# A change to a kernel

A Trainium2 kernel in raw Bass. Each change is traced through the code before it is run; then its result is given, and at the end why.

## The inputs

From the reference program:

~~~python
D_MODEL = 1024
BATCH = 1
SEQ = 512
DEPTH = 4
N_MIXERS = 3
N_A_LAYERS = (DEPTH + 2) // 3
N_B_LAYERS = (DEPTH + 1) // 3
N_C_LAYERS = DEPTH // 3
NORM_EPS = 1e-6
NEG_BIG = -1e30
LB_FLOOR = 1e-30
A_WIDTH = D_MODEL
A_HEAD_DIM = 128
A_HEADS = A_WIDTH // A_HEAD_DIM
A_CHUNK = 64
B_HEAD_DIM = 64
B_HEADS = D_MODEL // B_HEAD_DIM
B_WIDTH = B_HEADS * B_HEAD_DIM
DILATED_GROUPS = ((128, 1), (512, 4), (2048, 16))
B_N_GROUPS = len(DILATED_GROUPS)
ALIBI_MAX_EXP = 8.0
C_WIDTH = D_MODEL
C_CHUNK = 128
C_GROUPS = 8
C_GROUP_DIM = C_WIDTH // C_GROUPS
kernel_name = 'hybrid_hgrn2_dilated_gmlp'
_drawn_inputs = setup_inputs
def setup_inputs(seed: int = 0) -> dict:
    key = jax.random.key(seed)
    ks = jax.random.split(key, 16)
    nrm = jax.random.normal
    f32 = jnp.float32
    return {
        'x': nrm(ks[0], (BATCH, SEQ, D_MODEL), f32),
        'norm_w': 1.0 + 0.02 * nrm(ks[1], (DEPTH, D_MODEL), f32),
        'a_w_in': nrm(ks[2], (N_A_LAYERS, D_MODEL, 4 * A_WIDTH), f32) * D_MODEL ** -0.5,
        'a_lower_bounds': 0.1 * nrm(ks[3], (N_A_LAYERS, A_WIDTH), f32),
        'a_o_norm_w': 1.0 + 0.02 * nrm(ks[4], (N_A_LAYERS, A_HEAD_DIM), f32),
        'a_w_out': nrm(ks[5], (N_A_LAYERS, A_WIDTH, D_MODEL), f32) * A_WIDTH ** -0.5,
        'b_w_in': nrm(ks[6], (N_B_LAYERS, D_MODEL, (3 * B_N_GROUPS + 1) * B_WIDTH), f32) * D_MODEL ** -0.5,
        'b_q_norm_w': 1.0 + 0.02 * nrm(ks[7], (N_B_LAYERS, B_N_GROUPS, B_HEAD_DIM), f32),
        'b_k_norm_w': 1.0 + 0.02 * nrm(ks[8], (N_B_LAYERS, B_N_GROUPS, B_HEAD_DIM), f32),
        'b_w_out': nrm(ks[9], (N_B_LAYERS, B_WIDTH, D_MODEL), f32) * B_WIDTH ** -0.5,
        'c_w_in': nrm(ks[10], (N_C_LAYERS, D_MODEL, 3 * C_WIDTH), f32) * D_MODEL ** -0.5,
        'c_v_norm_w': 1.0 + 0.02 * nrm(ks[11], (N_C_LAYERS, C_WIDTH), f32),
        'c_v_norm_b': 0.02 * nrm(ks[12], (N_C_LAYERS, C_WIDTH), f32),
        'c_w_s': nrm(ks[13], (N_C_LAYERS, C_GROUPS, C_CHUNK, C_CHUNK), f32) * C_CHUNK ** -0.5,
        'c_b_s': 1.0 + 0.1 * nrm(ks[14], (N_C_LAYERS, C_GROUPS, C_CHUNK), f32),
        'c_w_out': nrm(ks[15], (N_C_LAYERS, C_WIDTH, D_MODEL), f32) * C_WIDTH ** -0.5,
    }
def setup_inputs(seed=0):
    import zlib
    import numpy as np
    out = dict(_drawn_inputs(seed))
    spreads = {}
    factors = {'a_lower_bounds': 8.0,
     'a_o_norm_w': 3.845,
     'b_q_norm_w': 8.0,
     'b_k_norm_w': 8.0,
     'c_v_norm_w': 8.0,
     'c_v_norm_b': 8.0}
    for name, (base, spread) in spreads.items():
        noise = np.random.default_rng([zlib.crc32(name.encode()), seed]).standard_normal(out[name].shape)
        drawn = base * np.exp(spread * noise) if base else spread * noise
        out[name] = __import__('jax').numpy.asarray(drawn.astype(out[name].dtype))
    for name, factor in factors.items():
        out[name] = (out[name] * factor).astype(out[name].dtype)
    return out
~~~

## The kernel

This version passes the check below. Parts that the changes do not touch are left out, as marked.

~~~python
from contextlib import ExitStack
import numpy as np
import concourse.bass as bass
from concourse import mybir
F32 = mybir.dt.float32
F32R = mybir.dt.float32r
U8 = mybir.dt.uint8
ALU = mybir.AluOpType
ACT = mybir.ActivationFunctionType
AX = mybir.AxisListType.X
P = 128
D = 1024
S = 512
KT = D // P
TT = S // P
HEADS = D // P
# ... lines 17 to 21 left out
A_PARTS = (1, 0, 2, 3)
B_PARTS = (0, 1, 3, 4, 5, 6, 7, 8, 2, 9)
A_CHUNKS, B_CHUNKS, OUT_CHUNKS = len(A_PARTS), len(B_PARTS), 8
# ... lines 25 to 33 left out
QUADS = (2, 8, 32)
G_STEPS = 2 + len(QUADS)
KEPT = 2 + 3 * len(QUADS)
# ... lines 37 to 39 left out
GELU_SCALE = 2 * (2 / np.pi) ** 0.5
# ... lines 41 to 48 left out
LAYER_IN = (HEADS * A_CHUNKS, HEADS * B_CHUNKS, C_V_CHUNKS + C_UG_CHUNKS, HEADS * A_CHUNKS)
IN0 = [sum(LAYER_IN[:n]) + OUT_CHUNKS * n for n in range(4)]
# ... lines 51 to 53 left out
def a_ring(par, c):
    return c // 2 * HALF + c % 2
def a_last_ring(par, c):
# ... lines 57 to 86 left out
    before = np.where(j >= i, j - i - P, MASKED)
# ... lines 88 to 96 left out
def build(nc, x, norm_w, a_w_in, a_lower_bounds, a_o_norm_w, a_w_out, b_w_in, b_q_norm_w, b_k_norm_w,
# ... lines 98 to 104 left out
    with ctx:
# ... lines 106 to 117 left out
        eps = sb("eps", [P, 1])
# ... lines 119 to 146 left out
        a_ss, at = carve(at, 3, TT)
# ... lines 148 to 192 left out
        scores2 = ctx.enter_context(nc.psum_tensor("scores2", [P, 2 * S], F32))
# ... lines 194 to 229 left out
        acc_ready = sem("acc_ready")
# ... lines 231 to 245 left out
        sd_done = sem("sd_done")
# ... lines 247 to 254 left out
        rs_done = sem("rs_done")
        o_ready = sem("o_ready")
        sq_done = sem("sq_done")
        oms_done = sem("oms_done")
        oroot_done = sem("oroot_done")
        on_done = sem("on_done")
        oT_ready = sem("oT_ready")
# ... lines 262 to 323 left out
        def static(v):
            return isinstance(v, int)
# ... lines 326 to 338 left out
        def h_part(buf, n, t, half):
            ks = slice(half * 4, half * 4 + 4)
# ... lines 341 to 367 left out
        def _(sp):
# ... lines 369 to 379 left out
            def load_layer(n, w, parts):
                per = len(parts)
# ... lines 382 to 397 left out
            for n in range(layers):
# ... lines 399 to 408 left out
                if n == 2:
# ... lines 410 to 412 left out
                    sp.dma_start(c_bs, c_b_s[0:1].to_broadcast([P, HEADS, P])).then_inc(s_cvec, 16)
# ... lines 414 to 422 left out
        def _(pool):
# ... lines 424 to 434 left out
            def layer_a(idx):
                H0 = HEADS * idx
# ... lines 437 to 461 left out
        def _(pe):
# ... lines 463 to 492 left out
            def wide(n, k, tiles):
                pe.wait_ge(y_lo, KT * n + k + 1)
                if k == 0:
                    pe.wait_ge(lo_done, OUT0[n] + 4)
                for t in tiles:
                    last = token_step(wide_bank(n, t)[:], None, k, t)
                    if k == KT - 1:
                        last.then_inc(out_ready, 1)
# ... lines 501 to 511 left out
            def lead_in(n):
                if n:
                    transpose_x(n, 2)
                for c in range(2):
                    if n % 3 == 0:
# ... lines 517 to 519 left out
                        pe.wait_ge(lo_done, IN0[n] + c + 1)
# ... lines 521 to 533 left out
            def v_unit(n, p, t):
                u = 4 * p + t
                bank = v_bank(u)
                if p == 0:
                    pe.wait_ge(lo_done, IN0[n] + 2)
# ... lines 539 to 541 left out
                elif u >= 4:
# ... lines 543 to 545 left out
                last.then_inc(acc_ready, 1)
            def layer_a(n, idx):
                H0 = HEADS * idx
                def body(j, par, proj, mix, end):
                    i = j * 2 + par
                    h = i + (H0 - 1)
                    prev = 1 - par
                    later = not static(h) or h > H0
                    def turn_v():
                        pe.wait_ge(v_act, h + 1)
                        if later:
# ... lines 557 to 561 left out
                    def scores(g):
                        bank = score[g]
                        pe.wait_ge(qk_lo_done, h + 1)
                        if later:
                            if g == 0:
                                pe.wait_ge(st_step, h * 3)
                            pe.wait_ge(sd_done, h * KEPT)
                        cols, to = (slice(0, S), bank[:]) if g == 0 else (slice(S, S + 256), bank[:, 0:256])
                        nc.tensor.matmul(to, ones_sq, qk_hi[:, cols], start=True, stop=False)
                        last = nc.tensor.matmul(to, ones_sq, qk_lo[:, cols], start=False, stop=True)
                        last.then_inc(g_ready, 1)
                    def quad_scores(r):
# ... lines 574 to 580 stand in the diff
                            last = nc.tensor.matmul(scores2[:, t * 256:t * 256 + 192], a_k[:, prev, tile], of,
                                                    start=True, stop=True)
                        last.then_inc(g_ready, 1)
                    def turn_k():
                        pe.wait_ge(keys_moved, h * LEVELS + LEVELS)
                        if later:
                            pe.wait_ge(kT_done, h)
                        for t in range(TT - 1):
# ... lines 589 to 591 left out
                    def states():
                        pe.wait_ge(kT_done, h + 1)
                        pe.wait_ge(vT_done, h + 1)
                        pe.wait_ge(sd_done, h * KEPT + KEPT)
# ... lines 596 to 599 left out
                    def values():
                        pe.wait_ge(sd_done, h * KEPT + KEPT)
                        pe.wait_ge(st_step, h * 3 + 3)
                        if later:
# ... lines 604 to 610 left out
                        last.then_inc(o_ready, 1)
                    def turn_o():
# ... lines 613 to 617 left out
                        last.then_inc(oT_ready, 1)
                    def bank_free(c):
                        first = static(i) and i == 0
                        if c == 0 and not first:
                            pe.wait_ge(v_act, i + H0)
                        if c == 1 and not first:
                            pe.wait_ge(gate_done, i + H0)
                        if c == 2:
                            pe.wait_ge(f_act, i + (H0 + 1))
                        if c == 3:
                            pe.wait_ge(q_done, i + (H0 + 1))
                    last_proj = static(i) and i == HEADS - 1
                    def gate_bank(*ks):
                        for k in ks:
                            if k == 0:
                                pe.wait_ge(lo_done, chunk(IN0[n], len(A_PARTS), HEADS // 2 - 1, 1, 3) + 1)
                                pe.wait_ge(q_done, H0 + HEADS)
                            last = feature_step(acc[1][:], a_last_ring(1, 3), k)
                            if k < KT - 1:
# ... lines 637 to 648 stand in the diff
                    if mix and not proj:
# ... lines 650 to 668 stand in the diff
                    if mix:
                        for g in range(2):
                            steps[g] = [lambda g=g: scores(g)]
                        steps[1].append(turn_v)
                        for r, at in ((0, 4), (1, 11), (2, 17)):
                            steps[at] = [lambda r=r: quad_scores(r)]
# ... lines 675 to 680 stand in the diff
                        for k in (KT - 3, KT - 2):
                            steps[3].append(lambda k=k: wide(n, k, (2, 3)))
                    for ks in range(len(A_PARTS) * KT):
                        c, k = divmod(ks, KT)
                        if proj and static(i) and i == 0 and c < 2:
                            last = feature_step(acc[c][:, 256:S], a_ring(par, c), k, slice(256, S))
                            if k == KT - 1:
                                last.then_inc(acc_ready, 1)
                        elif proj and not (last_proj and c == 3):
                            if k == 0:
                                pe.wait_ge(lo_done, chunk(IN0[n], len(A_PARTS), j, par, c) + 1)
                                bank_free(c)
                            last = feature_step(acc[c % 2][:], a_ring(par, c), k)
                            if k == KT - 1:
                                last.then_inc(acc_ready, 1)
                        for step in steps.get(ks, ()):
                            step()
                iterations(pe, body, peeled=1)
            def layer_b(n):
                def body(j, par, proj, mix, end):
# ... lines 701 to 703 left out
                    later = not static(h) or h > 0
                    def turn_qk(b, h=h, later=later):
# ... lines 706 to 712 left out
                        elif later:
                            pe.wait_ge((w_copied, w_diff)[b], h)
                        for t in range(TT):
                            of = b_raw[:, g * 4 + t, part * P:(part + 1) * P] if b < 6 else b_vf[:, t * P:(t + 1) * P]
                            last = nc.tensor.transpose(turn[b % 2][:, t * P:(t + 1) * P], of, ident[:])
# ... lines 718 to 783 left out
                    def first_half(*ks):
                        for k in ks:
                            if k == 0:
                                pe.wait_ge(vf_done, h + 1)
                                pe.wait_ge(bgate_done, h + 1)
                            wide(n, k, (0, 1))
# ... lines 790 to 823 left out
                    steps = {}
# ... lines 825 to 867 left out
            def layer_c(n):
# ... lines 869 to 890 left out
                for p in range(LAYER_IN[n] // 2):
                    if p < 4:
                        pe.wait_ge(lo_done, IN0[n] + 2 * p + 2)
# ... lines 894 to 900 left out
                    for c in range(2):
                        pe.wait_ge(lo_done, IN0[n] + 2 * p + c + 1)
# ... lines 903 to 910 left out
                        last.then_inc(acc_ready, 1)
# ... lines 912 to 929 left out
        def _(act):
            def split_hi(slot, landed_at, ring, n):
                act.wait_ge(raw_landed[slot], landed_at)
                nc.scalar.activation(w_hi[:, ring], raw[:, slot], ACT.Copy).then_inc(hi_done, 1)
            def split_chunks(n0, per, j, par, chunks, ring):
                for c in chunks:
                    slot, at = landed(n0, per, j, par, c)
                    split_hi(slot, at, ring(par, c), None)
# ... lines 938 to 940 left out
            def split_out(n, chunks):
                for c in chunks:
                    at = OUT0[n] + c
                    split_hi(at % RAW, 16 * (at // RAW + 1), OUT_RING[c], None)
# ... lines 945 to 948 left out
            def square(n, t):
# ... lines 950 to 958 left out
                nc.scalar.activation(stat[:, 4 + t:5 + t], stat[:, t:t + 1], ACT.Sqrt, scale=1.0 / D,
                                     bias=eps[:]).then_inc(root_done, 1)
# ... lines 961 to 996 left out
            def split_y(n, k):
                act.wait_ge(y_done, KT * n + k + 1)
                nc.scalar.activation(op_hi[:, k], y[:, k], ACT.Copy).then_inc(y_hi, 1)
            def output_chunks(n):
                act.wait_ge(out_ready, OUT_UNITS * n + WIDE)
                split_out(n, (7,))
                if n + 1 < layers:
                    split_first(n + 1, (0, 1))
            def layer_a(n, idx):
                H0, A0, per = HEADS * idx, ACC0[n], len(A_PARTS)
                def body(j, par, proj, mix, end):
                    i = j * 2 + par
                    h = i + (H0 - 1)
                    later = not static(h) or h > H0
                    def gate_sigmoid():
                        act.wait_ge(acc_ready, i * 4 + A0)
# ... lines 1013 to 1015 left out
                    def freed_y(*ks):
                        for k in ks:
                            act.wait_ge(h_free, (KT - 1) * (2 * idx) + k + 1)
                            split_y(n, k)
                    if mix and proj:
                        gate_sigmoid()
                    if mix:
                        act.wait_ge(vT_ready, h + 1)
                        if later:
# ... lines 1025 to 1036 stand in the diff
                        if static(i) and i == 0:
                            if n:
                                act.wait_ge(out_ready, OUT_UNITS * n)
                        else:
                            act.wait_ge(acc_ready, i * 4 + A0)
                        ring = a_last_ring if static(i) and i == HEADS - 1 else a_ring
                        split_chunks(IN0[n], per, j, par, (2, 3), ring)
                        act.wait_ge(acc_ready, i * 4 + (A0 + 1))
                        if not (static(i) and i < 2):
                            act.wait_ge(g_ready, i * G_STEPS + G_STEPS * (H0 - 1))
                        if not (static(i) and i + H0 == 0):
# ... lines 1048 to 1064 stand in the diff
                            act.wait_ge(g_ready, i * G_STEPS + (G_STEPS * (H0 - 1) + 2))
                        nc.scalar.activation(qk_hi, a_qk, ACT.Copy).then_inc(qk_hi_done, 1)
                    if proj:
                        act.wait_ge(acc_ready, i * 4 + (A0 + 3))
# ... lines 1069 to 1085 stand in the diff
                def body(j, par, proj, mix, end):
                    i = j * 2 + par
                    h = i - 1
                    later = not static(h) or h > 0
                    prev = 1 - par
                    def qk_out(b, h=h, later=later):
                        act.wait_ge(qkT_ready, h * B_TURNS + (b + 1))
                        if later:
# ... lines 1094 to 1096 left out
                        of, to = turn[b % 2][:], b_qk[:, b]
                        if g == 0:
                            of, to = by_residue(turn[b % 2]), by_token(to)
                        nc.scalar.activation(to, of, ACT.Copy, scale=vec[:, col:col + 1]).then_inc(qkT_done, 1)
                    def v_out():
                        act.wait_ge(qkT_ready, h * B_TURNS + B_TURNS)
                        if later:
# ... lines 1104 to 1106 left out
                    def exps(w, units):
                        act.wait_ge(m_done, h * B_SLOTS + (w + 1))
                        if later:
                            act.wait_ge(l_done, h * B_SLOTS + (w + 1 - B_SLOTS))
                        for k in units:
                            u = 2 * w + k
                            for e in range(2):
                                p = b_s[w % 2][:, k, e, keys_from(u):]
                                nc.scalar.activation(p, p, ACT.Exp, bias=b_m[:, 2 * u + e:2 * u + e + 1],
                                                     accum_out=b_l[:, 2 * u + e:2 * u + e + 1]).then_inc(e_done, 1)
                    def p_out(w):
                        act.wait_ge(pT_ready, h * 8 + (2 * w + 1))
                        if w or later:
# ... lines 1120 to 1132 left out
                    def weight():
                        act.wait_ge(w_diff, h + 1)
                        nc.scalar.activation(b_w, b_w, ACT.Sigmoid, scale=-1.0).then_inc(w_sig, 1)
# ... lines 1136 to 1145 left out
                    def unit(u):
                        bank = acc[u % 2]
                        act.wait_ge(acc_ready, i * B_BANKS + (B0 + u + 1))
# ... lines 1149 to 1156 left out
                    def group0_v():
                        act.wait_ge(acc_ready, i * B_BANKS + (B0 + B_UNITS + 1))
# ... lines 1159 to 1161 left out
                    def gate():
                        act.wait_ge(acc_ready, i * B_BANKS + (B0 + B_UNITS + 2))
                        if not (static(i) and i < 2):
                            act.wait_ge(bg_done, i - 1)
                        nc.scalar.activation(by_token(b_g[:, par]), by_residue(acc[1]), ACT.Copy).then_inc(bgate_done, 1)
                    def roots():
# ... lines 1168 to 1170 left out
                        nc.scalar.activation(b_rs, b_ss, ACT.Sqrt, scale=1.0 / 64, bias=eps[:]).then_inc(broot_done, 1)
                    def chunks(cs, free):
                        if free is not None:
                            act.wait_ge(acc_ready, i * B_BANKS + (B0 + free))
                        split_chunks(IN0[n], per, j, par, cs, b_ring)
                    def freed_y(k):
                        act.wait_ge(h_free, KT + k)
                        split_y(n, k)
# ... lines 1179 to 1205 left out
                    def next_chunk(c):
                        act.wait_ge(acc_ready, i * B_BANKS + (B0 + 8))
# ... lines 1208 to 1212 left out
                    if proj:
# ... lines 1214 to 1226 left out
                        if static(i) and i == HEADS - 1:
                            plan.append((98.2, lambda: act.wait_ge(acc_ready, i * B_BANKS + (B0 + B_UNITS))))
# ... lines 1229 to 1254 left out
            def layer_c(n):
# ... lines 1256 to 1262 left out
                def gelu(u, bank, width):
# ... lines 1264 to 1267 left out
                    nc.scalar.activation(c_z[:, u % 2, 0:width], c_z[:, u % 2, 0:width], ACT.Sigmoid,
                                         scale=GELU_SCALE).then_inc(sig_done, 1)
                for p in range(LAYER_IN[n] // 2):
# ... lines 1271 to 1289 left out
                    if p == 4:
                        for t in range(TT):
                            act.wait_ge(cms_done, t + 1)
                            nc.scalar.activation(c_mv[:, t, 2:3], c_mv[:, t, 1:2], ACT.Sqrt,
                                                 bias=eps[:]).then_inc(croot_done, 1)
# ... lines 1295 to 1321 left out
        def _(dve):
# ... lines 1323 to 1328 left out
            def split_lo_out(n, c):
                split_lo((OUT0[n] + c) % RAW, OUT_RING[c], OUT0[n] + c)
            def split_lo_first(n, c):
                split_lo((IN0[n] + c) % RAW, first_ring(c), IN0[n] + c)
            def scale(n, t):
# ... lines 1334 to 1360 left out
            def split_y(n, k):
                dve.wait_ge(y_hi, KT * n + k + 1)
                nc.vector.tensor_tensor(op_lo[:, k], y[:, k], op_hi[:, k].bitcast(F32),
                                        ALU.subtract).then_inc(y_lo, 1)
            def residual(n):
                def add(u):
                    if u < WIDE:
                        t, cols, of = u, slice(0, 512), wide_bank(n, u)[:]
                    else:
                        b, t = NARROW[u - WIDE]
                        cols, of = slice(512 + b * 256, 768 + b * 256), acc[u % 2][:, 0:256]
                    dve.wait_ge(out_ready, OUT_UNITS * n + u + 1)
                    nc.vector.tensor_tensor(xt[:, t, cols], xt[:, t, cols], of, ALU.add).then_inc(x_new, 1)
# ... lines 1374 to 1392 left out
            def bounds():
                steps = [0]
                def step(ins):
                    steps[0] += 1
                    ins.then_inc(bound_step, 1)
                    dve.wait_ge(bound_step, steps[0])
# ... lines 1399 to 1418 left out
            def layer_a(n, idx):
                H0 = HEADS * idx
# ... lines 1421 to 1424 left out
                def body(j, par, proj, mix, end):
# ... lines 1426 to 1428 left out
                    later = not static(h) or h > H0
                    def gate():
                        dve.wait_ge(g_act, h + 1)
                        nc.vector.tensor_tensor(a_gate[:, prev], acc[1][:], a_sig[:, 1], ALU.mult).then_inc(gate_done, 1)
                    def forget():
                        dve.wait_ge(f_act, i + (H0 + 1))
# ... lines 1435 to 1437 left out
                        dve.wait_ge(kf_done, i + (H0 + 1))
                    def decays(which):
                        for s in which:
# ... lines 1441 to 1445 left out
                            dve.wait_ge(t_step, i * LEVELS + (LEVELS * H0 + s + 1))
                    def query():
                        dve.wait_ge(q_act, i + (H0 + 1))
                        nc.vector.tensor_tensor(a_q[:, par], acc[1][:], a_sig[:, 0], ALU.mult).then_inc(q_done, 1)
                    def products():
                        q, k = a_q[:, par], a_k[:, par]
                        dve.wait_ge(q_done, i + (H0 + 1))
                        if not (static(i) and i + H0 == 0):
                            dve.wait_ge(qk_lo_done, i + H0)
                        nc.vector.tensor_tensor(a_qk[:, 0:S], q, k, ALU.mult)
                        nc.vector.tensor_tensor(q, q, a_t[:, par, 0:S], ALU.mult).then_inc(qf_done, 1)
                    def pair_products():
                        q, k = a_q[:, par], a_k[:, par]
                        dve.wait_ge(qf_done, i + (H0 + 1))
# ... lines 1460 to 1462 left out
                    def split_products():
                        dve.wait_ge(qk_hi_done, i + (H0 + 1))
                        nc.vector.tensor_tensor(qk_lo, a_qk, qk_hi.bitcast(F32), ALU.subtract).then_inc(qk_lo_done, 1)
                    def taken(g):
                        dve.wait_ge(g_ready, h * G_STEPS + (g + 1))
                    def move_queries(n):
                        m = 1 << n
                        nb = S // (2 * m)
                        start = 2 * S - 2 * S // m
                        decay = a_t[:, prev, start:start + 2 * nb].rearrange("p (b u) -> p b u", u=2)[:, :, 0]
                        q = a_q[:, prev].rearrange("p (b u m) -> p b u m", u=2, m=m)[:, :, 1, :]
                        nc.vector.tensor_tensor(q, q, decay.unsqueeze(2).to_broadcast([P, nb, m]),
                                                ALU.mult).then_inc(queries_moved, 1)
                    def moved(n):
                        dve.wait_ge(queries_moved, h * LEVELS + n)
                    def kept(count):
                        dve.wait_ge(sd_done, h * KEPT + count)
                    def far_queries(r):
                        m = QUADS[r]
                        nb = S // (4 * m)
                        start = 2 * S - 2 * S // m
                        decay = a_t[:, prev, start:start + 4 * nb].rearrange("p (b u) -> p b u", u=4)
                        q = a_q[:, prev].rearrange("p (b u m) -> p b u m", u=4, m=m)
                        far = a_far[:, prev].rearrange("p (b u m) -> p b u m", u=4, m=m)
                        moved(2 * r + 1)
                        nc.vector.tensor_tensor(far[:, :, 2:4], q[:, :, 2:4],
                                                decay[:, :, 1:3].unsqueeze(3).to_broadcast([P, nb, 2, m]),
                                                ALU.mult).then_inc(far_done, 1)
                    def farthest_queries(r):
                        m = QUADS[r]
                        nb = S // (4 * m)
                        start = 2 * S - 2 * S // m
                        decay = a_t[:, prev, start:start + 4 * nb].rearrange("p (b u) -> p b u", u=4)
                        far = a_far[:, prev].rearrange("p (b u m) -> p b u m", u=4, m=m)
                        dve.wait_ge(far_done, h * 6 + 2 * r + 1)
                        nc.vector.tensor_tensor(far[:, :, 1], far[:, :, 3],
                                                decay[:, :, 1].unsqueeze(2).to_broadcast([P, nb, m]),
                                                ALU.mult).then_inc(far_done, 1)
                    def keep_own():
                        mask = a_mask[:, 0:P].unsqueeze(1).to_broadcast([P, TT, P])
                        nc.vector.copy_predicated(a_sd, mask, score[0].rearrange("p (t c) -> p t c", t=TT)).then_inc(sd_done, 1)
                    def keep_pairs():
                        to = a_sd.rearrange("p t (b u) -> p t b u", u=2)[:, :, :, 1]
                        mask = a_mask[:, P:P + 64].unsqueeze(1).to_broadcast([P, TT, 64])
                        nc.vector.copy_predicated(to, mask, score[1][:, 0:256].rearrange("p (t b) -> p t b", t=TT)).then_inc(sd_done, 1)
                    def keep_quad(r, back):
# ... lines 1509 to 1511 left out
                        of = scores2[:].rearrange("p (t c) -> p t c", c=256)[:, :, 0:192]
                        of = of.rearrange("p t (x b c) -> p t x b c", x=2, b=nb)
                        of = (of[:, :, 0], of[:, :, 1, :, m:], of[:, :, 1, :, 0:m])[back - 1]
                        at = P + 64 + QUAD_MASK * r + (0, 96, 160)[back - 1]
                        wide = 4 * m - back * m
                        mask = a_mask[:, at:at + nb * wide].rearrange("p (b c) -> p b c", b=nb)
                        nc.vector.copy_predicated(to, mask.unsqueeze(1).to_broadcast([P, TT, nb, wide]),
                                                  of).then_inc(sd_done, 1)
                    def carry():
                        dve.wait_ge(kv_ready, h + 1)
                        if later:
                            dve.wait_ge(o_ready, h)
                        nc.vector.tensor_copy(a_st[:, 0], score[0][:, 0:P]).then_inc(st_step, 1)
                        for t in (1, 2):
                            dve.wait_ge(st_step, h * 3 + t)
                            decay = a_t[:, prev, 2 * S - 8 + t:2 * S - 7 + t]
# ... lines 1528 to 1541 stand in the diff
                    def into_y():
# ... lines 1543 to 1549 stand in the diff
                        if later:
                            dve.wait_ge(o_ready, h)
                        taken(0)
                        far_queries(0)
                        keep_own()
                        taken(1)
# ... lines 1556 to 1570 stand in the diff
                            kept(2 + 3 * r)
                            move_queries(2 * r + 1)
                            keep_quad(r, 1)
                            moved(2 * r + 2)
                            kept(3 + 3 * r)
                            move_queries(2 * r + 2)
                            keep_quad(r, 2)
                            kept(4 + 3 * r)
                            if r + 1 < len(QUADS):
                                far_queries(r + 1)
# ... lines 1581 to 1593 stand in the diff
                            if r == 2:
                                if not mix:
                                    query()
# ... lines 1597 to 1607 stand in the diff
                    if proj:
                        pair_products()
                    if mix:
                        carry()
# ... lines 1612 to 1624 stand in the diff
                dve.wait_ge(s_dist, 16)
                def body(j, par, proj, mix, end):
                    i = j * 2 + par
                    h = i - 1
                    prev = 1 - par
                    later = not static(h) or h > 0
                    def unit(u):
                        bank = acc[u % 2]
                        dve.wait_ge(u_act, i * 12 + (u + 1))
                        if mix and u % 4 == 0:
# ... lines 1635 to 1648 left out
                    def bias(w):
                        stream = w // 2
                        to_s = b_s[w % 2]
                        if w > 1 or later:
                            dve.wait_ge(pT_ready, h * 8 + 2 * (w - 1))
                        for e in range(2):
                            dve.wait_ge(s_ready, h * 8 + (2 * w + e + 1))
                            for g in (1, 2) if stream else (0,):
# ... lines 1657 to 1659 left out
                                of = score[e][:].rearrange("p (k c) -> p k c", k=2)
                                if w == 0:
                                    nc.vector.scalar_tensor_tensor(to_s[:, 0, e, P:], dist[:, P:], ratio, of[:, 0, P:],
# ... lines 1663 to 1670 left out
                    def peak(w):
                        of = b_s[w % 2]
# ... lines 1673 to 1680 left out
                    def normalise(w):
                        of, p = slice(4 * w, 4 * w + 4), b_s[w % 2]
                        dve.wait_ge(e_done, h * 16 + (4 * w + 4))
                        nc.vector.reciprocal(b_rl[:, of], b_l[:, of]).then_inc(l_done, 1)
# ... lines 1685 to 1719 left out
                    def gate():
                        dve.wait_ge(sg_done, h + 1)
                        nc.vector.tensor_tensor(b_sg, b_sg, b_g[:, prev], ALU.mult).then_inc(bg_done, 1)
                    def into_y():
                        dve.wait_ge(mg_sub, h + 1)
                        dve.wait_ge(w_sig, h + 1)
                        nc.vector.tensor_tensor(b_d, b_d, b_w, ALU.mult).then_inc(mg_mul, 1)
                        dve.wait_ge(mg_mul, h + 1)
                        nc.vector.tensor_tensor(b_d, b_d, b_t, ALU.add).then_inc(mg_add, 1)
                        dve.wait_ge(mg_add, h + 1)
                        dve.wait_ge(bg_done, h + 1)
                        nc.vector.tensor_tensor(y[:, h], b_d, b_sg, ALU.mult).then_inc(y_done, 1)
# ... lines 1732 to 1920 left out
~~~

## The check

Each version is built for the chip and then run in the instruction-level simulator with its race detector on. The run must end, and the outputs must be finite and agree with the reference within bounds. A version can fail by a data race, a semaphore race, a deadlock, NaN or inf, wrong values, a read of memory that it has not written, or a refusal by the build. The simulator fills memory that was never written with NaN and refuses most reads of bytes that still belong to an earlier tile.

## Change 1, to the kernel above

~~~diff
--- before.py
+++ after.py
@@ -574,7 +574,8 @@
                         m = QUADS[r]
                         pe.wait_ge(far_done, h * 6 + 2 * r + 2)
                         pe.wait_ge(keys_moved, h * LEVELS + 2 * r + 1)
-                        pe.wait_ge(sd_done, h * KEPT + 2 + 3 * r)
+                        if r or later:
+                            pe.wait_ge(sd_done, h * KEPT + (2 + 3 * r if r else 0))
                         for t in range(TT):
                             tile = slice(t * P, (t + 1) * P)
                             of = a_qq[:, prev, :, tile].rearrange("p x (h c) -> p x h c", c=4 * m)[:, :, :, m:]
@@ -637,12 +638,16 @@
                                 last.then_inc(h_free, 1)
                             else:
                                 last.then_inc(acc_ready, 1)
-                    def first_half(*ks):
+                    def first_tile(*ks):
                         for k in ks:
                             if k == 0:
                                 pe.wait_ge(v_act, h + 1)
+                            wide(n, k, (0,))
+                    def second_tile(*ks):
+                        for k in ks:
+                            if k == 0:
                                 pe.wait_ge(gate_done, h + 1)
-                            wide(n, k, (0, 1))
+                            wide(n, k, (1,))
                     def second_half(*ks):
                         for k in ks:
                             wide(n, k, (2, 3))
@@ -650,19 +655,26 @@
                         scores(0)
                         scores(1)
                         turn_v()
+                        gate_bank(3, 4, 5, 6, 7)
+                        quad_scores(0)
+                        first_tile(0, 1)
+                        second_tile(0, 1)
+                        first_tile(2)
+                        quad_scores(1)
+                        second_tile(2)
                         turn_o()
-                        quad_scores(0)
-                        gate_bank(0, 1, 2, 3, 4)
-                        quad_scores(1)
-                        gate_bank(5, 6, 7)
+                        first_tile(3)
+                        second_tile(3)
                         quad_scores(2)
-                        first_half(0, 1)
+                        first_tile(4)
+                        second_tile(4)
                         turn_k()
-                        first_half(2, 3)
+                        first_tile(5)
+                        second_tile(5)
                         states()
-                        first_half(4, 5)
+                        first_tile(6)
+                        second_tile(6)
                         values()
-                        first_half(6)
                         second_half(0, 1, 2, 3, 4)
                         return
                     steps = {}
@@ -675,6 +687,9 @@
                         steps[21] = [turn_k]
                         steps[23] = [states]
                         steps[27] = [values]
+                    if last_proj:
+                        for k in range(3):
+                            steps[24 + k] = [lambda k=k: gate_bank(k)]
                     if end:
                         steps.setdefault(3, []).append(turn_o)
                     if end and not mix:
@@ -1025,12 +1040,19 @@
                             act.wait_ge(o_ready, h)
                         nc.scalar.activation(a_vt, turn[0][:].rearrange("p (t c) -> p t c", t=TT),
                                              ACT.Copy).then_inc(vT_done, 1)
+                    def root(of):
+                        act.wait_ge(oms_done, of + 1)
+                        if not static(of) or of > 0:
+                            act.wait_ge(rs_done, of)
+                        nc.scalar.activation(a_ss[:, 1], a_ss[:, 0], ACT.Sqrt, scale=1.0 / P,
+                                             bias=eps[:]).then_inc(oroot_done, 1)
+                    last_proj = static(i) and i == HEADS - 1
                     if mix and not proj:
-                        act.wait_ge(acc_ready, i * 4 + (A0 - 1))
-                        split_out(n, (2, 3))
-                        freed_y(0, 1, 2, 3, 4)
+                        freed_y(0)
+                        root(h - 1)
+                        freed_y(1, 2)
                         gate_sigmoid()
-                        freed_y(5, 6)
+                        freed_y(3, 4, 5, 6)
                         act.wait_ge(g_ready, h * G_STEPS + 2)
                         split_out(n, (4, 5, 6))
                     if proj:
@@ -1048,17 +1070,25 @@
                             act.wait_ge(kf_done, i + H0)
                         nc.scalar.activation(a_t[:, par, 0:S], acc[0][:], ACT.Sigmoid)
                         nc.scalar.activation(a_sig[:, 2], acc[0][:], ACT.Sigmoid, scale=-1.0).then_inc(f_act, 1)
+                        if last_proj:
+                            split_out(n, (0,))
                         act.wait_ge(acc_ready, i * 4 + (A0 + 2))
                         if not (static(i) and i + H0 == 0):
                             act.wait_ge(q_done, i + H0)
                         nc.scalar.activation(a_sig[:, 0], acc[1][:], ACT.Sigmoid).then_inc(q_act, 1)
-                        split_chunks(IN0[n], per, j if par == 0 else j + 1, 1 - par, (0, 1), a_ring)
+                        if last_proj:
+                            split_out(n, (1,))
+                        else:
+                            split_chunks(IN0[n], per, j if par == 0 else j + 1, 1 - par, (0, 1), a_ring)
                     if mix:
                         act.wait_ge(kT_ready, h + 1)
                         if later:
                             act.wait_ge(kv_ready, h)
                         nc.scalar.activation(a_kt, spare[:, 0:3 * P].rearrange("p (t c) -> p t c", t=3),
                                              ACT.Copy).then_inc(kT_done, 1)
+                    if last_proj:
+                        act.wait_ge(acc_ready, i * 4 + (A0 + 3))
+                        split_out(n, (2,))
                     if proj:
                         act.wait_ge(qk_done, i + (H0 + 1))
                         if not (static(i) and i < 1):
@@ -1069,17 +1099,16 @@
                         if not (static(i) and i < 2):
                             act.wait_ge(vT_ready, i + (H0 - 1))
                         nc.scalar.activation(a_v[:, par], acc[0][:], ACT.Copy).then_inc(v_act, 1)
+                    if last_proj:
+                        split_out(n, (3,))
                     if mix:
                         act.wait_ge(o_ready, h + 1)
                         if not static(h) or h > 0:
                             act.wait_ge(oms_done, h)
                         nc.scalar.activation(a_sq, obank[:].rearrange("p (t c) -> p t c", t=TT),
                                              ACT.Square).then_inc(sq_done, 1)
-                        act.wait_ge(oms_done, h + 1)
-                        if not static(h) or h > 0:
-                            act.wait_ge(rs_done, h)
-                        nc.scalar.activation(a_ss[:, 1], a_ss[:, 0], ACT.Sqrt, scale=1.0 / P,
-                                             bias=eps[:]).then_inc(oroot_done, 1)
+                        if not last_proj:
+                            root(h)
                 iterations(act, body, peeled=1)
             def layer_b(n):
                 B0, per = ACC0[n], len(B_PARTS)
@@ -1528,14 +1557,15 @@
                             nc.vector.scalar_tensor_tensor(a_st[:, t], a_st[:, t - 1], decay,
                                                            score[0][:, t * P:(t + 1) * P],
                                                            ALU.mult, ALU.add).then_inc(st_step, 1)
-                    def o_norm():
-                        dve.wait_ge(sq_done, h + 1)
+                    def o_squares(of):
+                        dve.wait_ge(sq_done, of + 1)
                         nc.vector.tensor_reduce(a_ss[:, 0], a_sq, AX, ALU.add).then_inc(oms_done, 1)
-                        dve.wait_ge(oroot_done, h + 1)
+                    def o_norm(of):
+                        dve.wait_ge(oroot_done, of + 1)
                         nc.vector.reciprocal(a_ss[:, 2], a_ss[:, 1]).then_inc(rs_done, 1)
-                        dve.wait_ge(rs_done, h + 1)
-                        if later:
-                            dve.wait_ge(oT_ready, h)
+                        dve.wait_ge(rs_done, of + 1)
+                        if not static(of) or of > H0:
+                            dve.wait_ge(oT_ready, of)
                         nc.vector.tensor_tensor(a_on, obank[:].rearrange("p (t c) -> p t c", t=TT),
                                                 a_ss[:, 2].unsqueeze(2).to_broadcast([P, TT, P]),
                                                 ALU.mult).then_inc(on_done, 1)
@@ -1543,7 +1573,26 @@
                         dve.wait_ge(oT_ready, h)
                         nc.vector.scalar_tensor_tensor(y[:, i - 2], turn[1][:], vec[:, 16 + idx:17 + idx],
                                                        a_gate[:, par], ALU.mult, ALU.mult).then_inc(y_done, 1)
-                    if mix:
+                    last_proj = static(i) and i == HEADS - 1
+                    ring = a_last_ring if last_proj else a_ring
+                    if mix and not proj:
+                        move_queries(0)
+                        far_queries(0)
+                        farthest_queries(0)
+                        o_squares(h - 1)
+                        split_lo_out(n, 2)
+                        split_lo_out(n, 3)
+                        split_y(n, 0)
+                        dve.wait_ge(o_ready, h)
+                        taken(0)
+                        keep_own()
+                        split_y(n, 1)
+                        taken(1)
+                        kept(1)
+                        keep_pairs()
+                        gate()
+                        split_y(n, 2)
+                    elif mix:
                         move_queries(0)
                         if static(h) and h == 0:
                             dve.wait_ge(s_mask, 16)
@@ -1556,15 +1605,11 @@
                         kept(1)
                         farthest_queries(0)
                         keep_pairs()
-                    if mix and proj:
                         gate()
-                    ring = a_last_ring if static(i) and i == HEADS - 1 else a_ring
                     if proj:
                         split_lo_chunk(IN0[n], len(A_PARTS), j, par, 2, ring)
-                    if end:
+                    if end and not (mix and not proj):
                         into_y()
-                    if mix and not proj:
-                        split_lo_out(n, 2)
                     for r in range(len(QUADS)):
                         if mix:
                             taken(2 + r)
@@ -1581,13 +1626,15 @@
                             elif proj:
                                 query()
                             else:
-                                split_y(n, 2)
+                                split_y(n, 5)
                             keep_quad(r, 3)
                             if r + 1 < len(QUADS):
                                 farthest_queries(r + 1)
                         if proj:
                             if r == 0:
                                 split_lo_chunk(IN0[n], len(A_PARTS), j, par, 3, ring)
+                                if last_proj:
+                                    split_lo_out(n, 0)
                             if r == 1:
                                 forget()
                                 decays((0, 1, 2))
@@ -1597,11 +1644,11 @@
                                 decays((3, 4))
                         if mix and not proj:
                             if r == 0:
-                                split_lo_out(n, 3)
+                                split_y(n, 3)
+                                o_norm(h - 1)
                             if r == 1:
-                                gate()
-                            for k in {0: (), 1: (0, 1), 2: (3, 4, 5, 6)}[r]:
-                                split_y(n, k)
+                                split_y(n, 4)
+                                into_y()
                     if proj:
                         products()
                         decays((5, 6))
@@ -1612,13 +1659,17 @@
                     if proj:
                         split_products()
                     if mix and not proj:
+                        split_y(n, 6)
                         for c in (4, 5, 6):
                             split_lo_out(n, c)
-                    if proj:
+                    if last_proj:
+                        split_lo_out(n, 1)
+                    elif proj:
                         for c in (0, 1):
                             split_lo_chunk(IN0[n], len(A_PARTS), j if par == 0 else j + 1, 1 - par, c, a_ring)
-                    if mix:
-                        o_norm()
+                    if mix and not last_proj:
+                        o_squares(h)
+                        o_norm(h)
                 iterations(dve, body, peeled=1)
             def layer_b(n):
                 B0 = ACC0[n]
~~~

### Trace

1. Hunks in order.
 - PE `quad_scores`: the r=0 wait on `sd_done` drops from `h*KEPT+2` to `h*KEPT`, and disappears for the first head.
 - PE `first_half` splits into `first_tile` (waits `v_act`) and `second_tile` (waits `gate_done`).
 - PE drain trip (i=8, mix without proj) is reordered; `turn_o` moves after `quad_scores(1)`.
 - PE i=7: `gate_bank(0..2)` go to steps 24 to 26.
 - ACT: `root(of)` is factored out; the root of head 6 moves to i=8; output chunks 0 to 3 are split in i=7.
 - DVE: `o_squares` and `o_norm` are separated, head 6's are deferred to i=8, and the drain trip is reordered.
 - DVE: `split_lo_out` 0 and 1 move into i=7.

2. Ring order of output chunks. Old i=7 called `split_chunks(IN0[n], per, j + 1, 0, (0, 1), a_ring)`, which is sequence 32 and 33 of the layer, namely output chunks 0 and 1. `split_out(n,(0,))` names the same chunks. Does ring 0 still feed PE? ACT first waits `acc_ready` at `i*4+A0+1` (c=0 finished), and `A0+2` before chunk 1. Chunk 2 waits `28+A0+3`, equal to the old `32+A0-1`. DVE order is 2, 3, out 0, out 1, then 2, 3 in i=8, so `lo_done` stays in sequence. The value of `OUT_RING` is left out.

3. Early `gate_bank`. At step 24 of i=7 it waits `lo_done` for c=3, produced by DVE in r=0, and `q_done` at `H0+8`, produced in r=2. The q_act behind that needs c=1, finished at step 15. No cycle. `h_free` reaches 3 in i=7 and 7 in i=8, the counts `freed_y` uses. The c=2 reads of `op_hi` end at step 23 on the same PE, whose MATMULs complete in program order by the Trainium skill's TensorE page.

4. Deferred norm, i=8, H0=0: h=7, of=6.
 - `o_squares(6)` waits `sq_done` 7, given by ACT's Square in i=7.
 - `root(6)` waits `oms_done` 7 and `rs_done` 6 (head 5, done in i=6).
 - `o_norm(6)` waits `oroot_done` 7 and `oT_ready` 6 (turn_o of i=7).
 - The Square of head 7 waits `oms_done` 7; `root(7)` waits 8 and `rs_done` 7. Every count has its producer.

5. Is there a deadlock in i=8? PE runs gate_bank(3..7) with no unmet wait. `gate_sigmoid` on ACT follows it, after `freed_y(0)`, `root`, `freed_y(1,2)`. DVE does o_squares before `split_y(0)`, so root is fed. `turn_o` needs o_norm in r=0, whose `taken(2)` needs quad_scores(0), earlier on PE. `into_y` in r=1 needs turn_o, and `taken(3)` needs quad_scores(1), both earlier. `quad_scores(2)` needs `y_lo` 4 from `split_y(3)`, in r=0. `first_tile(6)` needs `split_y(6)`, after `carry`, which needs `states`, earlier on PE. The chain runs out.

6. New waits of the tiles. `first_tile(0)` drops `gate_done`; is tile 0's bank `acc[1]`? `wide_bank` is left out. `v_act` frees acc[0] and `gate_done` frees acc[1], so the split fits tile 0 on acc[0] and tile 1 on acc[1].

7. The relaxed `sd_done` wait. `quad_scores` writes `scores2[:, t*256:t*256+192]` for t=0..3, columns 0 to 959 of 1024, both banks. KEPT is 2+3*3=11: keep_own gives +1, keep_pairs +2, then three per quad. The old r=0 wait, `h*11+2`, held PE until DVE had finished reading `score[0]` and `score[1]`. If those are separate banks, the new wait `h*11` suffices, since the last reader of scores2 is keep_quad(2,3) of the previous head.

8. Are they separate? The definition of `score` is left out; the printed uses point to views of `scores2`.
 - `scores` waits `sd_done` at `h*KEPT` for both g. Separate score banks would need only the previous head's +2, whereas halves of scores2 need exactly the previous head's last quad read.
 - `states` fills the bank `carry` reads, `score[0]`. It reads no `a_sd` that the printed lines show, yet waits `h*KEPT+KEPT`: just what is needed if quad scores occupy score[0].
 - PSUM has 8 banks. acc (2), turn (2), scores2 (2), obank and spare make 8; two more score banks would make 10.
 - spare is likely a bank of its own and not turn[0], though its definition is left out.
 - `score[0].rearrange(...)` is called without `[:]`, as on an access pattern, while `scores2[:]`, `obank[:]` and `turn[0][:]` take it.

9. Does another wait of quad_scores(0) order the keeps?
 - Normal trip, h=3: `far_done` must reach 20, given by farthest_queries(0), after `kept(1)`. That covers keep_own, but `keep_pairs()` is issued after it. PE may therefore start writing scores2 while VectorE reads `score[1][:, 0:256]`.
 - Drain trip, h=7: far_queries(0) and farthest_queries(0) both precede keep_own. PE has gate_bank(3..7) in front of quad_scores(0), which is delay and no wait; neither keep is ordered.
 - `keys_moved` at `h*LEVELS+1` concerns keys and carries no keep.
 - First head: `r or later` is false, so no `sd_done` wait at all; keep_pairs stays uncovered.
 The Trainium skill's PSUM page says a TensorE write and a VectorE read in one bank and quadrant collide as a hardware error, with no arbitration.

10. Remaining places. `far_queries(0)` before `taken(0)` writes a_far of this parity; its last readers were head h-2's quad scores, which DVE awaited through `taken`. `o_norm(h-1)` reads obank before PE's `values`, since turn_o and its on_done count precede values, though turn_o's lines are left out. `y_done` still rises once per head, in order.

11. Weighing. Counts, chunk order and drain-trip dependencies hold. The one removed ordering that matters is `sd_done` at `h*KEPT+2` before quad_scores(0). With score as halves of scores2, which bank count and waits indicate, the matmul and the `copy_predicated` of keep_pairs are unordered from the first head. The forecast is a data race in PSUM; overwritten scores would come later. The doubt is the unseen definition of `score`.

Verdict before the run: it fails with a data race (chance of passing: 30 in 100).

### Result

The version failed with a data race.

~~~text
PsumBankConflict: PSUM bank conflict (core 0): PE WRITE(scores2) and the earlier DVE READ(scores2) both use PSUM bank 3, partitions 0-31, and nothing orders them: the earlier instruction is DVE instruction #63 and engine PE is only synchronized with DVE instructions through #62.
Prior Instruction I-11117 : DVE CopyPredicated out=[dt.float32@scratch_set+9217:[[17008, 128], [2, 256]]] in=[dt.uint8@a_mask_set+128:[[768, 128], [0, 4], [1, 64]], dt.float32@scores2_set+512:[[1024, 128], [1, 256]]]  update:S[sd_done]++1
Current Instruction I-1036 :  PE Matmult out=[dt.float32@scores2_set+512:[[1024, 128], [1, 192]]] in=[dt.float32@scratch_set+258:[[17008, 128], [512, 2], [8, 16], [1, 6]], dt.float32@scratch_set+2304:[[17008, 128], [1, 128]]] start_tensor_calc=True stop_tensor_calc=True tile_size=(128, 128) tile_position=(0, 0) 
~~~

## Trying a fix

Steps 8 and 9 found it: DVE #63 is `keep_pairs` reading `scores2+512`, and PE, synchronized through #62, rewrites that address in `quad_scores(0)`. The relaxed `sd_done` wait is the fault; `h * KEPT + 2` must cover both keeps, for every head.

~~~diff
--- before.py
+++ after.py
@@ -575,6 +575,5 @@
                         pe.wait_ge(far_done, h * 6 + 2 * r + 2)
                         pe.wait_ge(keys_moved, h * LEVELS + 2 * r + 1)
-                        if r or later:
-                            pe.wait_ge(sd_done, h * KEPT + (2 + 3 * r if r else 0))
+                        pe.wait_ge(sd_done, h * KEPT + 2 + 3 * r)
                         for t in range(TT):
                             tile = slice(t * P, (t + 1) * P)
~~~

The wait again orders the matmuls after `keep_own` and `keep_pairs`. In the drain trip `keep_pairs` needs `split_y(0)` and `split_y(1)`, fed by `freed_y` and `root(h - 1)`; their `h_free` counts come from `gate_bank(0)` and `gate_bank(1)` in the trip before, so no cycle arises. The remaining risk is a second fault behind left-out lines, such as the bank of tile 0 or the rings of the early output chunks. Success is likely. Chance of passing: 84 in 100.

The patched version passed the check.

The run confirms that the restored wait clears the reported conflict and that no deadlock or second fault shows in the simulator; the patched version was not run on a chip. It cures the fault: both keeps finish before the first quad's matmuls. Given up is only the relaxed r=0 wait, and with it the overlap of `quad_scores(0)` with `keep_pairs` and, in the drain trip, with `keep_own`. In the other trips `far_done` already ordered `keep_own` before these matmuls. The tile split, early `gate_bank` and deferred norm stay.

## Why change 1 failed

The Trainium skill's PSUM page gives the rule: a TensorE write and a VectorE read of one bank and quadrant must be kept apart, whatever names the code uses for the bank. Before the change, the r=0 count of `sd_done` did this for every head, since it came only after both keeps. A chip would be harmed where the two overlap, by `PSUM_COLLISION` and wrong data. It would also be harmed where a matmul of `quad_scores(0)` lands first, since the keep would then read quad scores at the addresses of its own scores. Neither was run on a chip.

The trace in hindsight. Step 1 is loose where it says that `split_lo_out` 0 and 1 move into i=7: by step 2's own reading of the indices, the old i=7 already split those two chunks on DVE through `split_lo_chunk`, and the change moves chunk 0 earlier within that trip. Step 9 decided it, and it holds. Step 8 rested on the left-out definition of `score` and inferred halves of `scores2` from waits and a bank count that was partly guessed; the message settles it by naming `scores2` as the keep's input. Step 6 (`wide_bank`), step 2 (`OUT_RING`) and the `turn_o` part of step 10 also rest on left-out lines. Since the patched version keeps the tile split, the early `gate_bank` and the deferred norm, its pass supports those in the simulator.

To carry over. When a change lowers a semaphore threshold in front of a PSUM write, list every access by another engine to the written banks and quadrants that the old count covered, and check that a remaining wait is met only after each one. Include accesses through another name for the same banks.
